# A change to a kernel

A Trainium2 kernel in raw Bass. Each change is traced through the code before it is run; then its result is given, and at the end why.

## The inputs

From the reference program:

~~~python
D_MODEL = 1024
BATCH = 1
SEQ = 512
DEPTH = 1
CHUNK = 64
N_HEADS = 8
HEAD_DIM = 64
D_ATTN = N_HEADS * HEAD_DIM
LEFT_CHUNKS = 8
BAND = (LEFT_CHUNKS + 1) * CHUNK
REL_CLIP = 128
N_REL = 2 * REL_CLIP + 1
D_CONV = D_MODEL // 2
CONV_W = 31
N_BRANCH = 2
D_IN = 2 * D_CONV + 3 * D_ATTN + N_BRANCH * D_MODEL
PEER_HEADS = 8
PEER_NKEYS = 128
PEER_N = PEER_NKEYS * PEER_NKEYS
PEER_DQ = 256
PEER_DH = PEER_DQ // 2
PEER_TOPK = 16
PEER_BLOCK = 128
EPS = 1e-6
NEG_INF = -1e30
kernel_name = 'hybrid_conv_chunkattn_peer_adaln'
_drawn_inputs = setup_inputs
def setup_inputs(seed: int = 0) -> dict:
    key = jax.random.key(seed)
    ks = jax.random.split(key, 24)
    f32 = jnp.float32
    def nrm(k, shape, scale):
        return jax.random.normal(k, shape, f32) * scale
    L, D = DEPTH, D_MODEL
    return {
        'x': nrm(ks[0], (BATCH, SEQ, D), 1.0),
        'c': nrm(ks[1], (BATCH, D), 1.0),
        'w_ada': nrm(ks[2], (L, D, 6 * D), 0.5 * D ** -0.5),
        'b_ada': nrm(ks[3], (L, 6 * D), 0.02),
        'norm1_g': 1.0 + nrm(ks[4], (L, D), 0.1),
        'norm2_g': 1.0 + nrm(ks[5], (L, D), 0.1),
        'w_in': nrm(ks[6], (L, D, D_IN), D ** -0.5),
        'conv_dw': nrm(ks[7], (L, CONV_W, D_CONV), CONV_W ** -0.5),
        'conv_b': nrm(ks[8], (L, D_CONV), 0.02),
        'conv_ln_g': 1.0 + nrm(ks[9], (L, D_CONV), 0.1),
        'conv_ln_b': nrm(ks[10], (L, D_CONV), 0.02),
        'w_conv_out': nrm(ks[11], (L, D_CONV, D), D_CONV ** -0.5),
        'q_norm_g': 1.0 + nrm(ks[12], (L, HEAD_DIM), 0.1),
        'k_norm_g': 1.0 + nrm(ks[13], (L, HEAD_DIM), 0.1),
        'rel_bias': nrm(ks[14], (L, N_HEADS, N_REL), 0.5),
        'w_attn_out': nrm(ks[15], (L, D_ATTN, D), D_ATTN ** -0.5),
        'w_out': nrm(ks[16], (L, D, D), D ** -0.5),
        'peer_wq': nrm(ks[17], (L, D, PEER_HEADS * PEER_DQ), D ** -0.5),
        'peer_keys': nrm(ks[18], (L, PEER_HEADS, 2, PEER_NKEYS, PEER_DH), PEER_DH ** -0.5),
        'peer_u': nrm(ks[19], (L, PEER_N, D), D ** -0.5),
        'peer_v': nrm(ks[20], (L, PEER_N, D), PEER_HEADS ** -0.5),
    }
def setup_inputs(seed=0):
    import zlib
    import numpy as np
    out = dict(_drawn_inputs(seed))
    spreads = {}
    factors = {'b_ada': 4.096,
     'norm1_g': 4.14,
     'norm2_g': 2.697,
     'conv_b': 8.0,
     'conv_ln_g': 4.216,
     'conv_ln_b': 23.077,
     'q_norm_g': 8.0,
     'k_norm_g': 8.0,
     'rel_bias': 4.995}
    for name, (base, spread) in spreads.items():
        noise = np.random.default_rng([zlib.crc32(name.encode()), seed]).standard_normal(out[name].shape)
        drawn = base * np.exp(spread * noise) if base else spread * noise
        out[name] = __import__('jax').numpy.asarray(drawn.astype(out[name].dtype))
    for name, factor in factors.items():
        out[name] = (out[name] * factor).astype(out[name].dtype)
    return out
~~~

## The kernel

This version passes the check below. Parts that the changes do not touch are left out, as marked.

~~~python
from contextlib import ExitStack
import numpy as np
import concourse.bass as bass
from concourse import mybir
ACT = mybir.ActivationFunctionType
ALU = mybir.AluOpType
AX = mybir.AxisListType
F32 = mybir.dt.float32
F32R = mybir.dt.float32r
U32 = mybir.dt.uint32
BF16 = mybir.dt.bfloat16
F16 = mybir.dt.float16
P = 128
T = 512
D = 1024
DC = D // P
TT = T // P
EPS = 1e-6
HEADS = 8
# ... lines 20 to 23 left out
PH = 8
TOPK = 16
# ... lines 26 to 28 left out
RING = 4
# ... lines 30 to 36 left out
GLU0, QK0, V0, MIX0 = 0, 8, 16, 20
# ... lines 38 to 41 left out
    if _m == GATES_FIRST - 1:
        MIX += [("out", _i) for _i in range(GATES_FIRST)]
    if _m >= GATES_FIRST:
        MIX += [("out", _m)]
Y_SUM, Y_SQ, Y_OUT = MIX0 + 7, MIX0 + 8, MIX0 + 2 * GATES_FIRST
WOUT0 = MIX0 + len(MIX)
WQ0 = WOUT0 + DC
# ... lines 49 to 55 stand in the diff
ND = T - P
DT = ND // P
GT = DT
PICKS = PH * TOPK
EARLY = 64
STEPS = SLABS - EARLY
CAND = ((0, 1, 16, 0), (1, 3, 8, 16), (4, 12, 4, 40))
# ... lines 63 to 71 left out
G_TURNS = ND // TURN_TOKENS
G_LAST = G_FIRST + G_TURNS * G_UNITS
POOL_FIRST, POOL_LAST = WQ0 + 2, FRONT + POOL_SLABS
assert G_LAST <= EARLY - 8 and G_UNITS % RING == 0
HB = 8
PARTS = 2
# ... lines 78 to 81 left out
FUSED = FRONT + EARLY
STEP0 = FUSED + 1
LAP = 4
# ... lines 85 to 94 left out
ADA = 6 * DC
# ... lines 96 to 101 left out
def block_program(nc, w_front, w_sh, w_ada, c_d, par_d, const_d, selt_d, x_d, toep_d, keys_d, u_d, v_d, u_rows_d, g_d, a_d, x2_d, out_d):
    ctx = ExitStack()
    with ctx:
        def sb(name, shape, dt=F32):
            return ctx.enter_context(nc.sbuf_tensor("sb_" + name, shape, dt))
        def sem(name):
            return ctx.enter_context(nc.semaphore(name))
        w_hi = sb("w_hi", [P, RING, 1024], F32R)
        w_lo = sb("w_lo", [P, RING, 1024], F32R)
        act_hi = sb("act_hi", [P, DC, T], F32R)
        act_lo = sb("act_lo", [P, DC, T], F32R)
        mix_hi = sb("mix_hi", [P, DC, T], F32R)
        mix_lo = sb("mix_lo", [P, DC, T], F32R)
# ... lines 115 to 122 left out
        mod = sb("mod", [P, ADA])
        small = sb("small", [P, 160])
        scr = sb("scr", [P, 13952])
        ident = const[:, 0:P]
# ... lines 127 to 140 left out
        vtok = at(0, [TT, 512])
        y = at(2048, [CC, T])
        U_W = TAPS - 1 + T
        u = at(4096, [CC, U_W])
        toep = at(6272, [2, T])
        toeps = [toep[:, 0, :], toep[:, 1, :], htok[:, 0:T], htok[:, T:2 * T]]
# ... lines 147 to 150 left out
        pt = at(r1, [2, TT, T])
        gate = at(r1, [DC, T])
        sq = at(11392, [2, T])
        rstd = at(12416, [T])
        cond = at(0, [1024])
        sqsum = (at(1024, [T]), at(10240, [T]))
        sh_w = at(2176, [DC, SH_ROW * P])
        sh_row = scr[0:1, 1536:1536 + SH_ROW * P]
        cond_col = small[:, 24:24 + DC]
        def sc(s):
            h, q = att(s)
            return at(11392 + h % 2 * (TT * (TT + 1) // 2 * P) + q * (q + 1) // 2 * P, [(q + 1) * P])
        tmp = at(12928, [2, T])
        scores = at(0, [TT, 2 * PH, NKEY])
        keys = at(8192, [2 * PH, NKEY])
        qf = at(10240, [2, T])
# ... lines 167 to 172 stand in the diff
        pos = wat(2560, 512).bitcast(U32).rearrange("p (t h k) -> p t h k", t=TT, h=PH)
        ijw = [at(o, [3, P]) for o in (12544, 11008)]
        rank = wat(3456, P).bitcast(BF16).rearrange("p (c k) -> p c k", c=2)
        ranku = wat(3712, 2 * P).bitcast(U32).rearrange("p (c k) -> p c k", c=2)
# ... lines 177 to 189 stand in the diff
        iota2 = at(13824, [P]).bitcast(F16).rearrange("p (o i b) -> p o i b", o=1, b=2)
        bw = scr[:, 11392:11392 + P * PARTS].bitcast(F16).rearrange("p (s n m t) -> p s n m t", s=2, m=PARTS, t=HB)
        ijb = scr[:, 10240:10624].bitcast(F16).rearrange("p (n m t) -> p n m t", m=2, t=HB)
        wt = at(10624, [ND])
        ga = at(11776, [2, ND])
        tiles = [[at((3 * s + k) * 4 * ND, [4 * ND]) for k in range(3)] for s in range(2)]
        g_old = [tiles[s][0].rearrange("p (n b t) -> p n b t", b=4, t=TB) for s in range(2)]
        g_new = [tiles[s][1].rearrange("p (n b t) -> p n b t", b=4, t=TB) for s in range(2)]
        a_old = [tiles[s][2].rearrange("p (b t) -> p b t", b=4) for s in range(2)]
        cf = at(9216, [2, ND])
        rows_a = x[:, :, :].rearrange("p (s a) t -> p s (a t)", s=4)
        rows_b = wide[:, :, :].rearrange("p (s a) t -> p s (a t)", s=4)
        acc = at(10240, [1024])
# ... lines 203 to 208 left out
        xend = at(0, [DC, T])
        oend = at(3 * 4 * ND, [DT, 1024])
# ... lines 211 to 223 left out
        bank = [ctx.enter_context(nc.psum_tensor(f"bank{b}", [P, 512], F32)) for b in range(8)]
# ... lines 225 to 228 left out
        UB = bank[4:8]
# ... lines 230 to 252 left out
        w_split = sem("w_split")
        w_used = sem("w_used")
# ... lines 255 to 264 left out
        a_pre = sem("a_pre")
        a_hi = sem("a_hi")
        a_lo = sem("a_lo")
        step = sem("step")
# ... lines 269 to 299 left out
        ijt_ok = sem("ijt_ok")
# ... lines 301 to 307 left out
        c_lo = sem("c_lo")
        ht_ok = sem("ht_ok")
        ht_cp = sem("ht_cp")
        x2_out = sem("x2_out")
        x2_in = sem("x2_in")
        idx_ok = sem("idx_ok")
        row_in = [sem(f"row_in{i}") for i in range(ROWS)]
        row_used = sem("row_used")
# ... lines 316 to 318 left out
        o_sum = sem("o_sum")
        o_cp = [sem(f"o_cp{i}") for i in range(2)]
        i2_ok = sem("i2_ok")
        t3_ok = sem("t3_ok")
        fin_ok = sem("fin_ok")
# ... lines 324 to 336 left out
        def _(sp):
            for i in range(2):
                half = slice(i * DC // 2, (i + 1) * DC // 2)
                sp.dma_start(x[:, half, :], x_d[half].rearrange("c p t -> p c t")).then_inc(x_in[i], 16)
            def load(n, slot, src):
                if not isinstance(n, int) or n >= RING:
                    sp.wait_ge(w_split, n - RING + 1)
# ... lines 344 to 371 left out
            load(FUSED, FUSED % RING, u_d[EARLY:EARLY + 1]).then_inc(w_in[FUSED % RING], 16)
            def tile_free(lap, first):
                if not first:
                    sp.wait_ge(c_mul, lap * (2 * LAP) - 2 * LAP)
# ... lines 376 to 382 left out
            def old_a(lap, s, first=False):
                tile_free(lap, first)
                for i in range(2):
                    sp.wait_ge(a_out[i], lap * (16 * LAP // 2) + 16 * LAP // 2)
                sp.dma_start(a_old[s], a_d[bass.ds(lap * LAP, LAP)].rearrange("a p t -> p a t")).then_inc(at_in[s], 16)
            def lap_loads(lap, s, first=False, last=False):
                def unit_load(c, src):
                    slot = (STEP0 + c) % RING
                    load(lap * (3 * LAP) + (STEP0 + c), slot, src).then_inc(w_in[slot], 16)
                for k in range(LAP):
# ... lines 393 to 398 left out
                    if first and k == 0:
                        for i in range(2):
                            sp.wait_ge(gw_out[i], 16 * ND // TB // 2)
# ... lines 402 to 406 left out
                    if k == 1 and last:
                        sp.wait_ge(c_mul, 2 * LAP * (LAPS - 1))
                        sp.wait_ge(x2_out, 16)
                        sp.dma_start(xend, x2_d.rearrange("c p t -> p c t")).then_inc(x2_in, 16)
# ... lines 411 to 416 left out
            for m in range(DC):
                sp.wait_ge(fin_ok, m + 1)
                sp.dma_start(out_d[m], xend[:, m, :]).then_inc(out_in[m % 2], 16)
# ... lines 420 to 422 left out
        def _(pool):
            pool.wait_ge(sh_sum, len(SH))
            nc.gpsimd.memset(u[:, :, 0:TAPS - 1], 0.0).then_inc(msk_ok, 1)
            for h in range(HEADS):
# ... lines 427 to 432 left out
                nc.gpsimd.memset(toeps[h % 4][0:CHUNK, T - CHUNK:T], MASKED).then_inc(msk_ok, 1)
            pool.wait_ge(o_ok, HEADS * TT)
# ... lines 435 to 440 left out
            def split_unit(n, slot):
                pool.wait_ge(w_round, n + 1)
                if isinstance(n, int):
                    pool.wait_ge(w_split, n)
                else:
                    pool.nop(nofuse=True)
                nc.gpsimd.tensor_tensor(w_lo[:, slot, :], stage[:, slot, :], w_hi[:, slot, :].bitcast(F32),
                                        ALU.subtract).then_inc(w_split, 1)
# ... lines 449 to 451 left out
            pool.dma_start(x2_d.rearrange("c p t -> p c t"), x[:, :, :]).then_inc(x2_out, 16)
# ... lines 453 to 455 left out
            pool.wait_ge(x2_out, 16)
# ... lines 457 to 462 left out
            for g in range(EARLY_DOTS):
                if g >= 3:
                    pool.wait_ge(row_used, g - 2)
                gather(EARLY_ROWS[g % 3], 0, g)
            n = 0
            for step_ in range(STEPS):
                for which in range(2):
                    for k in range(2):
                        pick = 2 * step_ + k + (0 if which else EARLY_DOTS)
                        if pick < PICKS:
                            if n >= ROWS:
                                pool.wait_ge(row_used, EARLY_DOTS + n - ROWS + 1)
                            elif n == 0:
                                pool.wait_ge(g_ok, ND // 4)
                            elif n == 1:
                                pool.wait_ge(row_used, EARLY_DOTS)
                            gather(n % ROWS, which, pick)
                            n += 1
        def round_unit(act, n, slot):
            act.wait_ge(w_in[slot], 16 * (n // RING + 1) if isinstance(n, int) else n[1])
            nn = n if isinstance(n, int) else n[0]
            if not isinstance(n, int) or n >= RING:
                act.wait_ge(w_used, nn - RING + 1)
            nc.scalar.activation(w_hi[:, slot, :], stage[:, slot, :], ACT.Copy).then_inc(w_round, 1)
        @block.scalar
        def _(act):
# ... lines 489 to 516 left out
            for i, (src, first, n) in enumerate(SH):
                act.wait_ge(sh_sum, i + 1)
                nc.scalar.activation(sh_row[:, first:first + n], src[0:1, 0:n], ACT.Copy).then_inc(sh_cp, 1)
# ... lines 520 to 522 left out
            nc.scalar.activation(mod[:, 0:SH_ROW], SHC[:, 0:SH_ROW], ACT.Copy).then_inc(sh_cp, 1)
# ... lines 524 to 539 left out
            def evac(n):
                pb = UB[n % 4][:, :]
                act.wait_ge(w_used, n + 1)
# ... lines 543 to 557 left out
            for tt in range(TT):
                if tt < TT - 1:
                    act.wait_ge(v_sum, tt + 1)
                else:
                    act.wait_ge(w_used, MIX0)
                nc.scalar.activation(vtok[:, tt, :], UB[tt][:, :], ACT.Copy).then_inc(v_ok, 1)
            for s in range(HEADS * TT + LAG + 1):
# ... lines 565 to 581 left out
                if r in (2 * TT, 4 * TT, 6 * TT):
                    pair = r // (2 * TT) - 1
                    act.wait_ge(o_ok, PAIR * (pair + 1))
                    nc.scalar.activation(mix_hi[:, CC + pair, :], UB[2 + pair % 2][:, :], ACT.Copy).then_inc(a_hi, 1)
                    hi += 1
            act.wait_ge(o_ok, HEADS * TT)
            nc.scalar.activation(mix_hi[:, CC + 3, :], UB[3][:, :], ACT.Copy).then_inc(a_hi, 1)
# ... lines 589 to 592 left out
            def mix_evac(n):
                kind = MIX[n - MIX0]
                if kind[0] == "gate":
                    _, m, br = kind
                    act.wait_ge(w_used, n + 1)
                    nc.scalar.activation(gate[:, m, :] if br else wide[:, m, :], UB[n % 4][:, :], ACT.Sigmoid).then_inc(sig_ok, 1)
            for n in range(MIX0, WOUT0):
# ... lines 600 to 609 left out
                if n == Y_OUT - 1:
                    for i in range(CC):
# ... lines 612 to 615 left out
                        nc.scalar.activation(mix_hi[:, i, :], y[:, i, :], ACT.Copy).then_inc(a_hi, 1)
                        hi += 1
            def merged_round(m):
                nonlocal hi
                if m == 0:
                    act.wait_ge(w_used, WOUT0 - 1)
# ... lines 622 to 637 left out
            for m in range(DC):
                norm_chunk(m, DC, small[:, 16 + m:17 + m], mod[:, 3 * DC + m:3 * DC + m + 1])
                if m in (5, DC - 1):
                    half = int(m == DC - 1)
                    act.wait_ge(ht_ok, 4 * half + 4)
                    nc.scalar.activation(htok[:, half * 512:half * 512 + 512], XB[half][:, :], ACT.Copy).then_inc(ht_cp, 1)
            def wq_evac(c):
                n = WQ0 + c
                act.wait_ge(w_used, n + 1)
                if c >= 2:
                    act.wait_ge(ks_ok, c - 1)
                nc.scalar.activation(qf[:, c % 2, :], UB[n % 4][:, :], ACT.Copy).then_inc(qf_ok, 1)
# ... lines 650 to 665 left out
            def slab(t, per, b, first=False):
                q = t * per + b
                if not first:
                    k = (b - 1) % 4
                    act.wait_ge(w_used, q + FRONT)
                    if not isinstance(q, int) or q >= 3:
                        act.wait_ge(a_out[k % 2], (t * (per // 2) + (b - 1) // 2) * 16)
                    nc.scalar.activation(ga[:, k % 2, :], UB[k][:, 0:ND], ACT.Gelu).then_inc(ge_ok, 1)
# ... lines 674 to 679 left out
            def list_copies(tt, pos):
                act.wait_ge(ijt_ok, tt + 1)
# ... lines 682 to 696 left out
            def g_turn(it, first):
                for b in range(G_UNITS):
# ... lines 699 to 701 left out
                    for j in [2 * n + k for n in share(TURN_BATCHES, b) for k in range(2)]:
                        part, o = divmod(4 * j, TB)
                        s = part % 2
                        if o == 0 and not (first and part < 2):
                            act.wait_ge(gw_out[s], it * (16 * TURN_TOKENS // TB // 2) + 16 * (part // 2))
# ... lines 707 to 717 left out
            def c_high(idx, pos, unit):
                act.wait_ge(c_mul, idx + 1)
                act.wait_ge(w_used, unit - 3 * LAP + 1)
                nc.scalar.activation(mix_hi[:, pos % C_RING, 0:ND], cf[:, pos % 2, :], ACT.Copy).then_inc(c_hi, 1)
            def gelu_new(q, par, unit):
                act.wait_ge(w_used, unit + 1)
                nc.scalar.activation(ga[:, par, :], bank[6 + par][:, 0:ND], ACT.Gelu).then_inc(ge_ok, 1)
            def gelu_dots(lap, par):
                act.wait_ge(row_used, lap_used(lap) + (2 * PICKS_LAP - 2))
# ... lines 727 to 729 left out
            act.wait_ge(row_used, EARLY_DOTS)
            nc.scalar.activation(g3[:, 0:EARLY_DOTS], dot_early, ACT.Gelu).then_inc(g8_ok, AHEAD_LAPS)
            act.wait_ge(a_out[0], 16 * EARLY // 2)
            gelu_new(EARLY, 0, FUSED)
            def lap_ops(j, off, dots=True, last=False):
# ... lines 735 to 740 left out
                for k in range(LAP):
                    idx = lap * (2 * LAP) + 2 * k
# ... lines 743 to 749 left out
                    if isinstance(lap, int) and lap == 0 and k == 0:
                        act.wait_ge(a_out[1], 16 * EARLY // 2)
                    else:
                        act.wait_ge(c_mul, idx)
# ... lines 754 to 762 left out
            for half in range(2):
                for tt in (0, 2):
                    act.wait_ge(o_sum, half * DT + tt + 1)
                    nc.scalar.activation(oend[:, tt, half * 512:half * 512 + 512], bank[half * DT + tt][:, :],
                                         ACT.Copy).then_inc(o_cp[half], 1)
        @block.vector
        def _(dve):
            count = {"step": 0}
            def link(ins):
                count["step"] += 1
                ins.then_inc(step, 1)
                dve.wait_ge(step, count["step"])
# ... lines 775 to 778 left out
            def split_unit(n, slot):
                dve.wait_ge(w_round, n + 1)
                nc.vector.tensor_tensor(w_lo[:, slot, :], stage[:, slot, :], w_hi[:, slot, :].bitcast(F32),
                                        ALU.subtract).then_inc(w_split, 1)
# ... lines 783 to 788 left out
            def ada_unit(n, src, by, arrived, value):
                dve.wait_ge(arrived, value)
                nc.vector.tensor_tensor_reduce(src, src, by, 1.0, 0.0, ALU.mult, ALU.add,
                                               mod[:, n:n + 1]).then_inc(ada_used, 1)
# ... lines 793 to 814 left out
            def norm_scale(width, beside=None):
                count["ms"] = count.get("ms", 0) + 1
                nc.vector.tensor_scalar(rstd, STAT[:, :], 1.0 / width, EPS, ALU.mult, ALU.add).then_inc(ms_ok, 1)
# ... lines 818 to 821 left out
            def normal(m):
                nc.vector.tensor_tensor(wide[:, m, :], x[:, m, :], rstd, ALU.mult).then_inc(n_pre, 1)
# ... lines 824 to 831 left out
            for m in range(DC + 1):
                if m < DC:
# ... lines 834 to 836 left out
                    nc.vector.scalar_tensor_tensor(out=small[:, 8 + m:9 + m], in0=mod[:, DC + m:DC + m + 1],
                                                   scalar=small[:, 48 + m:49 + m], in1=col("g1", m),
                                                   op0=ALU.add, op1=ALU.mult).then_inc(mod_ok, 1)
# ... lines 840 to 844 left out
            def conv(first, n):
                for k in range(first, min(first + n, CC * TAPS)):
# ... lines 847 to 853 left out
                    else:
                        dve.wait_ge(tap_ok, k - 1)
                        ins = nc.vector.scalar_tensor_tensor(out=y[:, i, :], in0=src, scalar=wt, in1=y[:, i, :],
# ... lines 857 to 860 left out
            for n in range(MIX0):
# ... lines 862 to 866 left out
                if 0 <= j < QK0 and j % 2 == 1:
                    i = j // 2
                    dve.wait_ge(w_used, j + 1)
                    dve.wait_ge(sig_ok, i + 1)
                    nc.vector.tensor_tensor(u[:, i, TAPS - 1:], tmp[:, i % 2, :], UB[j % 4][:, :],
                                            ALU.mult).then_inc(u_ok, 1)
# ... lines 873 to 879 left out
                if n > V0:
                    for m in range((n - V0 - 1) * 3, min((n - V0) * 3, 8)):
                        dve.wait_ge(rb_ok, m + 1)
                        dve.wait_ge(qk_ok, m + 1)
                        nc.vector.scalar_tensor_tensor(out=wide[:, m, :], in0=wide[:, m, :],
                                                       scalar=small[:, 40:41] if m < 4 else col("kg"),
                                                       in1=XB[m % 2][:, :], op0=ALU.mult, op1=ALU.mult
                                                       ).then_inc(qkn_ok, 1)
                if 4 <= n < MIX0 - 1:
                    done = conv(done, 6 if n < V0 else 5)
            def o_lo(pair):
                nonlocal lo
                dve.wait_ge(a_hi, lo + 1)
                nc.vector.tensor_tensor(mix_lo[:, CC + pair, :], UB[2 + pair % 2][:, :],
                                        mix_hi[:, CC + pair, :].bitcast(F32), ALU.subtract).then_inc(a_lo, 1)
                lo += 1
            for s in range(HEADS * TT + 3):
# ... lines 897 to 901 left out
                if s < HEADS * TT:
# ... lines 903 to 907 left out
                    dve.wait_ge(msk_ok, h + 2)
                    link(nc.vector.tensor_tensor_reduce(sc(s), SB[s % 4][:, 0:n],
                                                        toeps[h % 4][:, T - n:T], 1.0, LOWEST, ALU.add, ALU.max,
                                                        small[:, 112 + s % 8:113 + s % 8]))
                    nc.vector.tensor_scalar(small[:, 120 + s % 8:121 + s % 8], small[:, 112 + s % 8:113 + s % 8], -1.0,
                                            None, ALU.mult).then_inc(sb_ok, 1)
                if r >= 0:
# ... lines 915 to 922 stand in the diff
                n = MIX0 + MIX.index(("out", m))
                dve.wait_ge(w_used, n + 1)
                dve.wait_ge(sig_ok, CC + 2 * m + 2)
                a = mark(nc.vector.tensor_tensor(wide[:, m, :], wide[:, m, :], UB[n % 4][:, :], ALU.mult))
# ... lines 927 to 932 stand in the diff
                done = conv(done, 6)
            dve.wait_ge(tap_ok, CC * TAPS)
            nc.vector.memset(small[:, 60:61], 0.0).then_inc(conv_ok, 1)
            dve.wait_ge(y_sum, 1)
            link(nc.vector.tensor_scalar(rstd, XB[0][:, :], 1.0 / 512, None, ALU.mult))
            for i in range(CC):
                nc.vector.tensor_tensor(y[:, i, :], y[:, i, :], rstd, ALU.subtract).then_inc(y_ok, 1)
            split_unit(Y_SUM + 3, (Y_SUM + 3) % RING)
            dve.wait_ge(sq_used, 2 * DC + CC)
            norm_scale(512)
            for i in range(CC):
                nc.vector.tensor_tensor(y[:, i, :], y[:, i, :], rstd, ALU.mult).then_inc(y_nrm, 1)
            split_unit(Y_SQ + 3, (Y_SQ + 3) % RING)
            for i in range(CC):
                lo_part(mix_lo[:, i, :], y[:, i, :], mix_hi[:, i, :])
            ada_at = ADA_FIRST
            for n in range(Y_OUT, WOUT0):
                split_unit(n + 2, (n + 2) % RING)
                ada_rest(ada_at)
                ada_at += 1
                if MIX[n - 1 - MIX0][0] == "out":
                    merge(MIX[n - 1 - MIX0][1])
# ... lines 955 to 957 left out
            assert ada_at == ADA_FIRST + WOUT0 - MIX0 and Y_SQ + 3 == Y_OUT + 1
# ... lines 959 to 968 left out
            for n in range(WOUT0, WQ0 + 1):
# ... lines 970 to 973 left out
                if m >= 0:
                    dve.wait_ge(w_used, n)
                    nc.vector.scalar_tensor_tensor(out=x[:, m, :], in0=UB[(n - 1) % 4][:, :],
                                                   scalar=mod[:, 2 * DC + m:2 * DC + m + 1], in1=x[:, m, :],
                                                   op0=ALU.mult, op1=ALU.add).then_inc(x2_ok, 1)
# ... lines 979 to 1045 left out
            def indices(tt, piece):
                part, rest = ((0, 0), (0, 1), (0, 2), (0, 3), (1, 2), (1, 3), (2, 2))[piece]
                pv = pos[:, tt, :, :].rearrange("p h k -> p (h k)")
                if part == 0 and rest == 0:
# ... lines 1050 to 1052 left out
                    link(nc.vector.tensor_copy(sif.rearrange("p (two r h) -> p h two r", two=2, r=TOPK),
                                               si[:, tt, :, :].rearrange("p (h two) r -> p h two r", two=2)))
                    link(nc.vector.tensor_copy(ranks[:, 0:2, :], ranku))
                r8, r4, rp = ranks[:, 0, :], ranks[:, 1, :], ranks[:, 2, :]
                if part == 0 and rest == 1:
                    link(nc.vector.tensor_scalar(r8, r8, -1.0, 0.0, ALU.add, ALU.max))
                    link(nc.vector.scalar_tensor_tensor(out=r8, in0=r4, scalar=-6.0, in1=r8, op0=ALU.add, op1=ALU.max))
                    mark(nc.vector.tensor_scalar(rstart, r8, 8.0, 8.0, ALU.mult, ALU.add))
                    mark(nc.vector.tensor_scalar(rstart2, r8, 4.0, 24.0, ALU.mult, ALU.add))
                    by_pick = rank.rearrange("p c (k h) -> p c h k", h=PH)
                    link(nc.vector.tensor_copy(by_pick[:, 0, :, :], r8.rearrange("p (h k) -> p h k", h=PH)))
                    link(nc.vector.scalar_tensor_tensor(out=rstart, in0=r8, scalar=16.0, in1=rstart, op0=ALU.mult, op1=ALU.min))
                    link(nc.vector.tensor_tensor(rstart, rstart, rstart2, ALU.min))
                    link(nc.vector.tensor_tensor(by_pick[:, 1, :, :], rp.rearrange("p (h k) -> p h k", h=PH),
                                                 rstart.rearrange("p (h k) -> p h k", h=PH), ALU.subtract))
                    if tt >= 2:
                        dve.wait_ge(ijt_ok, tt - 1)
                if part < 2 and rest == 2:
                    link(nc.vector.tensor_tensor(rank_eq.rearrange("p (r c) -> p r c", c=P),
                                                 rank[:, part:part + 1, :].to_broadcast([P, TOPK, P]),
                                                 rank_of.rearrange("p (r c) -> p r c", c=P), ALU.is_equal))
                    six = sif.rearrange("p (two r o h) -> p two r o h", two=2, r=TOPK, o=1)[:, part, :, :, :]
# ... lines 1075 to 1092 stand in the diff
                    if tt == GT:
                        i3, j3 = ijw[tt % 2][:, 0, :], ijw[tt % 2][:, 1, :]
                        mark(nc.vector.scalar_tensor_tensor(out=idx3[:, 0, :], in0=i3, scalar=float(NKEY),
                                                            in1=j3, op0=ALU.mult, op1=ALU.add))
                        mark(nc.vector.scalar_tensor_tensor(out=idx3[:, 1, :], in0=j3, scalar=float(NKEY),
                                                            in1=i3, op0=ALU.mult, op1=ALU.add))
                        link(nc.vector.tensor_copy(w3, ijw[tt % 2][:, 2, :]))
                        nc.vector.memset(small[:, 61:62], 0.0).then_inc(idx_ok, 1)
            for h in range(PH):
                topk_pair([(0, h), (1, h)])
                if h % 2:
                    topk_pair([(2, h - 1), (2, h)])
            for h in range(0, PH, 2):
                topk_pair([(GT, h), (GT, h + 1)])
            for tt in range(TT):
# ... lines 1108 to 1113 stand in the diff
                indices(0, piece)
            def weight_parts(tt):
                dve.wait_ge(ijt_cp, 3 * tt + 3)
                t = wt[:, tt * P:(tt + 1) * P].rearrange("p (n t) -> p n t", t=HB)
                part = [bw[:, tt % 2, :, m, :] for m in range(PARTS)]
                link(nc.vector.tensor_scalar(part[0], t, GATE_UNIT, None, ALU.mult))
                link(nc.vector.scalar_tensor_tensor(out=part[1], in0=t, scalar=GATE_UNIT, in1=part[0],
                                                    op0=ALU.mult, op1=ALU.subtract))
            link(nc.vector.tensor_copy(iota2, iota.rearrange("p (o i b) -> p o i b", o=1, b=1).to_broadcast([P, 1, P, 2])))
            def hot_batch(it, n, first):
                s = n % 2
                if not (first and n < 2):
# ... lines 1126 to 1132 left out
                nc.vector.tensor_tensor(hot_w[:, s, :, :, :, :], hot_j,
                                        parts.rearrange("p (m a) o b -> p m a o b", m=PARTS).to_broadcast([P, PARTS, HB // 2, P, 2]), ALU.mult
                                        ).then_inc(hot_ok, 1)
            def dot(slot, turns, out):
                dve.wait_ge(row_in[slot], turns * 16)
                nc.vector.tensor_tensor_reduce(row(slot), row(slot), htok[:, :], 1.0, 0.0, ALU.mult, ALU.add,
                                               out).then_inc(row_used, 1)
            def accumulate(slot, turns, seen, k):
# ... lines 1141 to 1143 left out
                else:
                    dve.wait_ge(row_used, seen)
                nc.vector.scalar_tensor_tensor(out=acc, in0=row(slot), scalar=w8[:, k:k + 1], in1=acc,
                                               op0=ALU.mult, op1=ALU.add).then_inc(row_used, 1)
            def c_product(idx, pos, a, g):
                if not isinstance(idx, int) or idx >= 2:
                    dve.wait_ge(c_lo, idx - 1)
                nc.vector.tensor_tensor(cf[:, pos % 2, :].rearrange("p (n t) -> p n t", t=TB),
                                        a.rearrange("p (n t) -> p n t", t=TB), g, ALU.mult).then_inc(c_mul, 1)
            def c_low(idx, pos):
                dve.wait_ge(c_hi, idx + 1)
                nc.vector.tensor_tensor(mix_lo[:, pos % C_RING, 0:ND], cf[:, pos % 2, :],
                                        mix_hi[:, pos % C_RING, 0:ND].bitcast(F32), ALU.subtract).then_inc(c_lo, 1)
            def old_product(idx, pos, turns, s, k):
                dve.wait_ge(old_in[s], turns * 16)
                dve.wait_ge(at_in[s], turns * 16)
                c_product(idx, pos, a_old[s][:, k, :], g_old[s][:, :, k, :])
            def new_product(idx, pos, turns, s, k, gelus):
                dve.wait_ge(new_in[s], turns * 16)
                dve.wait_ge(ge_ok, gelus)
                c_product(idx, pos, ga[:, k % 2, :], g_new[s][:, :, k, :])
            dve.wait_ge(ht_cp, 2)
            def early_dot(g):
                dot(EARLY_ROWS[g % 3], g // 3 + 1, dot_early[:, g:g + 1])
            def g_turn(it, first):
                weight_parts(it)
                for b in range(G_UNITS):
                    split_unit(it * G_UNITS + (FRONT + G_FIRST + b + 2), (FRONT + G_FIRST + b + 2) % RING)
                    for n in share(TURN_BATCHES, b):
                        hot_batch(it, n, first)
                    if b in PIECE_UNITS:
                        indices(it + 1, PIECE_UNITS.index(b))
            dve.wait_ge(x2_out, 16)
            for n in (4, 5):
                split_unit(POOL_LAST + n, (POOL_LAST + n) % RING)
            for it in range(G_TURNS):
                g_turn(it, it == 0)
            for b in range(EARLY - G_LAST):
                split_unit(FRONT + G_LAST + b + 2, (FRONT + G_LAST + b + 2) % RING)
                if b < EARLY_DOTS:
                    early_dot(b)
            nc.vector.memset(acc, 0.0).then_inc(acc_zero, 1)
            split_unit(FUSED + 2, (FUSED + 2) % RING)
            old_product(0, 0, 1, 0, 0)
            c_low(0, 0)
            def lap_ops(j, off, dots=True, last=False):
                lap, s = j * 2 + off, off % 2
                turns, turns1 = j + (off // 2 + 1), j + ((off + 1) // 2 + 1)
                def split_at(c):
                    if not (last and c > 3 * LAP - 2):
                        split_unit(lap * (3 * LAP) + (STEP0 + c), (STEP0 + c) % RING)
                def add(k):
# ... lines 1196 to 1209 left out
                for k in range(LAP):
                    idx = lap * (2 * LAP) + 2 * k
                    split_at(3 * k + 2)
                    new_product(idx + 1, 2 * k + 1, turns, s, k, lap * LAP + (EARLY + k + 1))
                    take(2 * k)
                    split_at(3 * k + 3)
                    c_low(idx + 1, 2 * k + 1)
                    if not (last and k == LAP - 1):
                        if k < LAP - 1:
                            old_product(idx + 2, 2 * k + 2, turns, s, k + 1)
                        else:
                            old_product(idx + 2, 2 * k + 2, turns1, 1 - s, 0)
                    take(2 * k + 1)
                    split_at(3 * k + 4)
                    if not (last and k == LAP - 1):
                        c_low(idx + 2, 2 * k + 2)
                    if k == 0:
                        dve.wait_ge(g8_ok, lap + 1)
                        nc.vector.tensor_tensor(w8, w3[:, bass.ds(lap * PICKS_LAP, PICKS_LAP)],
                                                g3[:, bass.ds(lap * PICKS_LAP, PICKS_LAP)], ALU.mult
                                                ).then_inc(w8_ok, 1)
                        dve.wait_ge(w8_ok, lap + 1)
                    add(2 * k)
                    add(2 * k + 1)
            lap_ops(0, 0)
            with dve.Fori(0, DOT_LAPS // 2) as j:
                lap_ops(j, 1)
                lap_ops(j, 2)
            for lap in range(DOT_LAPS, LAPS):
                lap_ops(lap // 2, lap % 2, dots=False, last=(lap == LAPS - 1))
# ... lines 1240 to 1251 stand in the diff
            def sum_squares(m, n, lhs=None, out=None):
                nonlocal sums
                pe.wait_ge(sq_ok, sums + 1)
                nc.tensor.matmul(STAT[:, :] if out is None else out, ones if lhs is None else lhs,
                                 sq[:, sums % 2, :], start=(m == 0), stop=(m == n - 1)).then_inc(sq_used, 1)
                sums += 1
            def product(out, slot, dcs, rhs_hi, rhs_lo, col0=0, squares={}):
                for i, dc in enumerate(dcs):
                    for k in squares.get(i, ()):
                        sum_squares(k, CC)
                    w = slice(col0 + dc * P, col0 + (dc + 1) * P)
                    nc.tensor.matmul(out, w_hi[:, slot, w], rhs_hi[:, dc, :], start=(i == 0), stop=False)
                    nc.tensor.matmul(out, w_hi[:, slot, w], rhs_lo[:, dc, :], start=False, stop=False)
                    last = nc.tensor.matmul(out, w_lo[:, slot, w], rhs_hi[:, dc, :], start=False,
                                            stop=(i == len(dcs) - 1))
                return last
            def unit(n, squares={}):
                pe.wait_ge(w_split, n + 1)
                if n >= 4:
                    pe.wait_ge(*sums_read(n - 4))
                product(UB[n % 4][:, :], n % RING, range(DC), act_hi, act_lo, squares=squares).then_inc(w_used, 1)
            def chunk(n, width, dc, first_lo):
                pe.wait_ge(a_lo, first_lo + dc + 1)
                w = slice(dc * P, (dc + 1) * P)
                for j in range(n, n + width):
                    if dc == 0:
                        pe.wait_ge(w_split, j + 1)
# ... lines 1279 to 1284 left out
                    if dc == DC - 1:
                        last.then_inc(w_used, 1)
            def norm_sums(k):
# ... lines 1288 to 1291 left out
                pe.wait_ge(sq_ok, sums)
# ... lines 1293 to 1321 left out
            pe.wait_ge(w_split, MIX0)
# ... lines 1323 to 1330 left out
            for tt in range(TT):
# ... lines 1332 to 1344 left out
                else:
                    last.then_inc(w_used, RING)
# ... lines 1347 to 1358 left out
            def turned(r):
                pe.wait_ge(p_ok, r + 1)
                if r == 0:
                    pe.wait_ge(v_ok, TT)
# ... lines 1363 to 1387 left out
            pe.wait_ge(pt_ok, HEADS * TT)
            pe.wait_ge(sb_ok, HEADS * TT)
            def mix_unit(n):
# ... lines 1391 to 1397 left out
                pe.wait_ge(w_split, n + 1)
# ... lines 1399 to 1404 left out
                product(XB[m % 2][:, :], n % RING, range(CC, 2 * CC), mix_hi, mix_lo).then_inc(w_used, 1)
# ... lines 1406 to 1431 left out
            for m in range(DC + 2):
                if m < DC:
                    pe.wait_ge(a_pre, DC + m + 1)
                    nc.tensor.transpose(XB[m // 4][:, m % 4 * P:(m % 4 + 1) * P], wide[:, m, GT * P:(GT + 1) * P],
                                        ident).then_inc(ht_ok, 1)
# ... lines 1437 to 1440 left out
            for c in range(2, 2 * PH):
                unit(WQ0 + c)
                key_scores(c - 1)
            key_scores(2 * PH - 1)
            pe.wait_ge(sc_ok, 2 * PH)
            def slab(t, per, b):
                q = t * per + b
                pe.wait_ge(w_split, q + (FRONT + 1))
                if isinstance(q, int) and q < 4:
                    pe.wait_ge(*sums_read(FRONT - 4 + q))
                else:
                    pe.wait_ge(ge_ok, q - 3)
                product(UB[b % 4][:, 0:ND], b % RING, range(DC), act_hi[:, :, 0:ND], act_lo[:, :, 0:ND]
                        ).then_inc(w_used, 1)
            for q in range(4):
                slab(0, 4, q)
# ... lines 1457 to 1465 stand in the diff
            for q in range(LIST_SLAB // 4 * 4, G_FIRST + 1):
                if q == LIST_SLAB + 2:
                    pe.wait_ge(ijt_cp, 3)
                if q < G_FIRST:
                    slab(0, 4, q)
                if q == LIST_SLAB:
                    lists(0, q)
            def g_turn(it, first):
                for b in range(G_UNITS):
                    if b == LIST_UNIT + 2 and it + 1 < DT:
                        pe.wait_ge(ijt_cp, 3 * it + 6)
                    slab(it, G_UNITS, G_FIRST + b)
                    if b == LIST_UNIT and it + 1 < DT:
                        lists(it + 1, it * G_UNITS + G_FIRST + b)
                    for t in [n * HB + k for n in share(TURN_BATCHES, b) for k in range(HB)]:
                        j, n = t // 4, t // HB
                        if t % 4 == 0 and not (first and j < 4):
# ... lines 1483 to 1485 left out
                        for m in range(PARTS):
                            last = nc.tensor.matmul(bank[j % 4][:, (t % 4) * P:(t % 4 + 1) * P],
# ... lines 1488 to 1491 left out
                            last.then_inc(g_ok, 1)
            for it in range(G_TURNS):
                g_turn(it, it == 0)
            for q in range(G_LAST, EARLY):
                slab(0, 4, q)
            def new_slab(n, slot, par, gelus):
# ... lines 1498 to 1517 stand in the diff
                lap = j * 2 + off
# ... lines 1519 to 1541 stand in the diff
        k, n = w.shape
        return w.reshape(k // P, P, n // P, P).transpose(2, 1, 0, 3).reshape(n // P, P, k)
    def cols(v):
        return np.asarray(v).reshape(-1, P).T
    w = {k: np.asarray(v) for k, v in i.items()}
    w_in = units(w["w_in"][0])
    w_mix = np.concatenate([units(w["w_conv_out"][0]), units(w["w_attn_out"][0])], axis=2)
# ... lines 1549 to 1555 left out
    w_ada = w["w_ada"][0].T.reshape(ADA, P, D)
# ... lines 1557 to 1596 left out
~~~

## The check

Each version is built for the chip and then run in the instruction-level simulator with its race detector on. The run must end, and the outputs must be finite and agree with the reference within bounds. A version can fail by a data race, a semaphore race, a deadlock, NaN or inf, wrong values, a read of memory that it has not written, or a refusal by the build. The simulator fills memory that was never written with NaN and refuses most reads of bytes that still belong to an earlier tile.

## Change 1, to the kernel above

~~~diff
--- before.py
+++ after.py
@@ -49,7 +49,7 @@
 FRONT = WQ0 + 2 * PH
 SLABS = NKEY
 TB = 32
-AHEAD = (7, 11, 15)
+AHEAD = (HEADS * TT, HEADS * TT + 1, HEADS * TT + 2)
 LAG = 6
 PAIR = 2 * TT
 assert LAG == 6 and PAIR == 8
@@ -167,6 +167,7 @@
         wf = wide[:, :, :].rearrange("p a b -> p (a b)")
         def wat(off, n):
             return wf[:, off:off + n]
+        xf = x[:, :, :].rearrange("p a b -> p (a b)")
         sv = wat(0, 1024).rearrange("p (t c k) -> p t c k", t=TT, c=16)
         si = wat(1024, 1024).bitcast(U32).rearrange("p (t c k) -> p t c k", t=TT, c=16)
         top = wat(2048, 512).rearrange("p (t h k) -> p t h k", t=TT, h=PH)
@@ -177,13 +178,14 @@
         sif = at(12928, [P]).bitcast(BF16)
         rank_eq = scr[:, 8192:8192 + 1024].bitcast(BF16)
         rank_of = scr[:, 9216:9216 + 1024].bitcast(BF16)
+        ident16 = scr[:, 13056:13056 + P // 2].bitcast(BF16)
+        eights = xf[:, 2048:3072].bitcast(BF16).rearrange("p (c r k) -> p c r k", c=2, r=TOPK // 2)
         mr = at(12928, [2, NKEY])
         cand = at(13184, [2, CANDS])
         cand2 = at(13440, [2, CANDS])
         ranks = wat(3072, 3 * P).rearrange("p (c k) -> p c k", c=3)
         rstart, rstart2 = wat(3584, P), wat(3968, P)
         gb = at(0, [2, NKEY, TB])
-        xf = x[:, :, :].rearrange("p a b -> p (a b)")
         hot_ij = [v.bitcast(F16).rearrange("p (c a i b) -> p c a i b", c=2, a=HB // 2, b=2)
                   for v in (xf[:, 3072:4096], wat(0, 1024))]
         hot_w = xf[:, 0:1024 * PARTS].bitcast(F16).rearrange("p (s m a i b) -> p s m a i b", s=2, m=PARTS, a=HB // 2, b=2)
@@ -915,8 +917,6 @@
                     dve.wait_ge(ri_ok, r + 1)
                     nc.vector.tensor_scalar(sc(r), sc(r), small[:, 136 + r % 8:137 + r % 8],
                                             None, ALU.mult).then_inc(p_ok, 1)
-                if s in AHEAD:
-                    split_unit(MIX0 + AHEAD.index(s), (MIX0 + AHEAD.index(s)) % RING)
                 if s >= PAIR + 9 and (s - 9) % PAIR == 0:
                     o_lo((s - 9) // PAIR - 1)
             def merge(m):
@@ -927,6 +927,8 @@
                 b = mark(nc.vector.tensor_tensor(gate[:, m, :], gate[:, m, :], XB[m % 2][:, :], ALU.mult))
                 dve.wait_ge(step, b)
                 nc.vector.tensor_tensor(wide[:, m, :], wide[:, m, :], gate[:, m, :], ALU.add).then_inc(m_ok, 1)
+            for n in range(MIX0, MIX0 + len(AHEAD)):
+                split_unit(n, n % RING)
             o_lo(3)
             for n in range(MIX0, Y_SUM):
                 split_unit(n + 3, (n + 3) % RING)
@@ -1075,18 +1077,21 @@
                     by_head = rank_eq.rearrange("p (r k h) -> p r k h", r=TOPK, k=TOPK)
                     link(nc.vector.tensor_tensor(by_head, by_head, six.to_broadcast([P, TOPK, TOPK, PH]), ALU.mult))
                 if part < 2 and rest == 3:
-                    for n in (8, 4, 2):
-                        link(nc.vector.tensor_tensor(rank_eq[:, 0:n * P], rank_eq[:, 0:n * P],
-                                                     rank_eq[:, n * P:2 * n * P], ALU.add))
-                    link(nc.vector.tensor_tensor(ijw[tt % 2][:, part, :].rearrange("p (h k) -> p k h", h=PH),
-                                                 rank_eq[:, 0:P].rearrange("p (k h) -> p k h", h=PH),
-                                                 rank_eq[:, P:2 * P].rearrange("p (k h) -> p k h", h=PH), ALU.add))
+                    if tt >= 1 and part == 0:
+                        dve.wait_ge(ijt_ok, tt)
+                    sums = eights[:, part, :, :].rearrange("p r k -> p (r k)")
+                    link(nc.vector.tensor_tensor(sums, rank_eq[:, 0:8 * P], rank_eq[:, 8 * P:16 * P], ALU.add))
+                    if tt == GT:
+                        for n in (4, 2):
+                            link(nc.vector.tensor_tensor(sums[:, 0:n * P], sums[:, 0:n * P],
+                                                         sums[:, n * P:2 * n * P], ALU.add))
+                        link(nc.vector.tensor_tensor(ijw[tt % 2][:, part, :], sums[:, 0:P], sums[:, P:2 * P], ALU.add))
                 if part == 2:
                     dve.wait_ge(te_ok, tt + 1)
                     e = top[:, tt, :, :]
                     link(nc.vector.tensor_reduce(small[:, 64:72], e, AX.X, ALU.add))
                     link(nc.vector.reciprocal(small[:, 72:80], small[:, 64:72]))
-                    nc.vector.tensor_tensor(ijw[tt % 2][:, 2, :].rearrange("p (h k) -> p h k", h=PH), e,
+                    nc.vector.tensor_tensor(ijw[tt % 2][:, 2, :].rearrange("p (k h) -> p h k", h=PH), e,
                                             small[:, 72:80].rearrange("p (h o) -> p h o", o=1).to_broadcast(
                                                 [P, PH, TOPK]), ALU.mult).then_inc(ijw_ok, 1)
                     dve.wait_ge(ijw_ok, tt + 1)
@@ -1108,6 +1113,7 @@
                 below_top(tt)
             dve.wait_ge(ro_ok, 1)
             dve.wait_ge(w_split, POOL_LAST)
+            link(nc.vector.tensor_copy(ident16, ident))
             for piece in range(7):
                 if piece % 2 == 0:
                     split_unit(POOL_LAST + piece // 2, (POOL_LAST + piece // 2) % RING)
@@ -1240,12 +1246,13 @@
             for half in range(2):
                 dve.wait_ge(o_sum, half * DT + 2)
                 nc.vector.tensor_copy(oend[:, 1, half * 512:half * 512 + 512], bank[half * DT + 1][:, :]).then_inc(o_cp[half], 1)
-            dve.wait_ge(x2_in, 16)
-            for m in range(DC):
-                dve.wait_ge(t3_ok, m + 1)
-                nc.vector.scalar_tensor_tensor(out=xend[:, m, :], in0=bank[(m + 6) % 8][:, :],
-                                               scalar=mod[:, 5 * DC + m:5 * DC + m + 1], in1=xend[:, m, :],
-                                               op0=ALU.mult, op1=ALU.add).then_inc(fin_ok, 1)
+                if half == 0:
+                    dve.wait_ge(x2_in, 16)
+                for m in range(half * DC // 2, (half + 1) * DC // 2):
+                    dve.wait_ge(t3_ok, m + 1)
+                    nc.vector.scalar_tensor_tensor(out=xend[:, m, :], in0=bank[(m + 6) % 8][:, :],
+                                                   scalar=mod[:, 5 * DC + m:5 * DC + m + 1], in1=xend[:, m, :],
+                                                   op0=ALU.mult, op1=ALU.add).then_inc(fin_ok, 1)
         @block.tensor
         def _(pe):
             sums = 0
@@ -1457,9 +1464,11 @@
             def lists(tt, q):
                 pe.wait_ge(ijw_ok, tt + 1)
                 pe.wait_ge(ge_ok, q - 1)
-                for c in range(3):
-                    last = nc.tensor.transpose(UB[(q + 2) % 4][:, c * P:(c + 1) * P], ijw[tt % 2][:, c, :], ident)
-                last.then_inc(ijt_ok, 1)
+                for c in range(2):
+                    for r in range(TOPK // 2):
+                        nc.tensor.matmul(UB[(q + 2) % 4][:, c * P:(c + 1) * P], eights[:, c, r, :], ident16,
+                                         start=(r == 0), stop=(r == TOPK // 2 - 1))
+                nc.tensor.transpose(UB[(q + 2) % 4][:, 2 * P:3 * P], ijw[tt % 2][:, 2, :], ident).then_inc(ijt_ok, 1)
             with pe.Fori(1, LIST_SLAB // 4) as turn:
                 for b in range(4):
                     slab(turn, 4, b)
@@ -1498,20 +1507,42 @@
                 pe.wait_ge(w_split, n + 1)
                 pe.wait_ge(ge_ok, gelus)
                 product(bank[6 + par][:, 0:ND], slot, range(DC), act_hi[:, :, 0:ND], act_lo[:, :, 0:ND]).then_inc(w_used, 1)
-            def v_slab(n, slot, idx, c, first=False, final=False):
+            def v_half(slot, c, half, first=False, final=False):
+                w = slice(half * 512, half * 512 + 512)
+                for tt in range(DT):
+                    out, t = bank[half * DT + tt][:, :], slice(tt * P, (tt + 1) * P)
+                    nc.tensor.matmul(out, mix_hi[:, c, t], w_hi[:, slot, w], start=first, stop=False)
+                    nc.tensor.matmul(out, mix_hi[:, c, t], w_lo[:, slot, w], start=False, stop=False)
+                    last = nc.tensor.matmul(out, mix_lo[:, c, t], w_hi[:, slot, w], start=False, stop=final)
+                    if final:
+                        last.then_inc(o_sum, 1)
+                return last
+            def v_slab(n, slot, idx, c, first=False):
                 pe.wait_ge(w_split, n + 1)
                 pe.wait_ge(c_lo, idx + 1)
-                for half in range(2):
-                    w = slice(half * 512, half * 512 + 512)
-                    for tt in range(DT):
-                        out, t = bank[half * DT + tt][:, :], slice(tt * P, (tt + 1) * P)
-                        nc.tensor.matmul(out, mix_hi[:, c, t], w_hi[:, slot, w], start=first, stop=False)
-                        nc.tensor.matmul(out, mix_hi[:, c, t], w_lo[:, slot, w], start=False, stop=False)
-                        last = nc.tensor.matmul(out, mix_lo[:, c, t], w_hi[:, slot, w], start=False, stop=final)
-                        if final:
-                            last.then_inc(o_sum, 1)
-                if not final:
-                    last.then_inc(w_used, 1)
+                v_half(slot, c, 0, first)
+                v_half(slot, c, 1, first).then_inc(w_used, 1)
+            def turned_out(m):
+                out = bank[(m + 6) % 8]
+                for tt in range(DT):
+                    nc.tensor.transpose(out[:, tt * P:(tt + 1) * P], oend[:, tt, m * P:(m + 1) * P], ident)
+                nc.tensor.transpose(out[:, ND:T], acc[:, m * P:(m + 1) * P], ident).then_inc(t3_ok, 1)
+            def last_slabs(n, slots, idx, c):
+                pe.wait_ge(w_split, n + 1)
+                pe.wait_ge(c_lo, idx + 1)
+                v_half(slots[0], c, 0)
+                pe.wait_ge(w_split, n + 2)
+                pe.wait_ge(c_lo, idx + 2)
+                v_half(slots[1], c + 1, 0, final=True)
+                v_half(slots[0], c, 1)
+                pe.wait_ge(o_cp[0], DT)
+                pe.wait_ge(row_used, 2 * PICKS)
+                for m in range(DC // 2):
+                    turned_out(m)
+                v_half(slots[1], c + 1, 1, final=True)
+                pe.wait_ge(o_cp[1], DT)
+                for m in range(DC // 2, DC):
+                    turned_out(m)
             new_slab(FUSED, FUSED % RING, 0, EARLY - 1)
             pe.wait_ge(g_cp, ND // 4)
             def lap_ops(j, off, first=False, last=False):
@@ -1519,23 +1550,17 @@
                 for k in range(LAP):
                     idx, n = lap * (2 * LAP) + 2 * k, lap * (3 * LAP) + (STEP0 + 3 * k)
                     slot = (STEP0 + 3 * k) % RING
+                    if last and k == LAP - 1:
+                        last_slabs(n, (slot, (slot + 1) % RING), idx, 2 * k)
+                        break
                     v_slab(n, slot, idx, 2 * k, first=(first and k == 0))
-                    end = last and k == LAP - 1
-                    if not end:
-                        new_slab(n + 1, (slot + 1) % RING, (k + 1) % 2, lap * LAP + (EARLY + k))
-                    v_slab(n + (1 if end else 2), (slot + (1 if end else 2)) % RING, idx + 1, 2 * k + 1, final=end)
+                    new_slab(n + 1, (slot + 1) % RING, (k + 1) % 2, lap * LAP + (EARLY + k))
+                    v_slab(n + 2, (slot + 2) % RING, idx + 1, 2 * k + 1)
             lap_ops(0, 0, first=True)
             with pe.Fori(0, LAPS // 2 - 1) as j:
                 lap_ops(j, 1)
                 lap_ops(j, 2)
             lap_ops(LAPS // 2 - 1, 1, last=True)
-            pe.wait_ge(row_used, 2 * PICKS)
-            for m in range(DC):
-                pe.wait_ge(o_cp[m // 4], DT)
-                out = bank[(m + 6) % 8]
-                for tt in range(DT):
-                    nc.tensor.transpose(out[:, tt * P:(tt + 1) * P], oend[:, tt, m * P:(m + 1) * P], ident)
-                nc.tensor.transpose(out[:, ND:T], acc[:, m * P:(m + 1) * P], ident).then_inc(t3_ok, 1)
 def layouts(i):
     f = lambda a: np.ascontiguousarray(np.asarray(a))
     def units(w):
~~~

### Trace

1. Hunks in order.
- AHEAD moves from steps (7, 11, 15) to (32, 33, 34).
- `xf` is defined earlier, over the same bytes of `x`.
- New `ident16` covers scr words 13056..13120 as bf16. New `eights` covers `xf[:, 2048:3072]`, bf16 [2, 8, 128].
- DVE's ahead splits leave the attention loop and stand after it, before `o_lo(3)`.
- `indices` keeps eight partial sums in `eights`. Only tt == GT folds to `ijw`, now in (k h) order, and the weights follow that order.
- DVE copies `ident` to `ident16`.
- DVE's final adds are interleaved per half.
- `lists` becomes 2×8 accumulating bf16 matmuls plus one transpose.
- `v_slab` is split, and `last_slabs` and `turned_out` reorder the tail (banks 0–7; `o_sum`, `o_cp`, `t3_ok`, `w_used`).

2. Ahead splits. DVE's loop has s = 0..34 and ACT's has s = 0..38. The ACT lines that use AHEAD are left out; if they still round at s in AHEAD, units 20, 21, 22 are rounded at s = 32, 33, 34. Could DVE and ACT wait on each other there? DVE issues its last `p_ok` inside its loop, before `split_unit(20)` waits `w_round` 21, so ACT's late steps need nothing behind the new splits. At s = 33 DVE runs `o_lo(2)`, whose `a_hi` comes from r = 24 on ACT, which LAG 6 puts at s = 30, before the rounds. `o_lo(3)` comes after the splits, and ACT's last `a_hi` after its loop. The order of `w_split` stays 20, 21, 22, then `split_unit(n + 3)` from 23. No cycle appears.

3. `ident16` bytes. `sif` ends at 13056, `cand` starts at 13184 and `iota2` at 13824. `ijw[0]` is 12544..12928 and `ga` ends at 12544. `mr` = `at(12928, [2, NKEY])` spans 12928..13184, so it does cover `ident16`. `mr` belongs to the top-k work, which precedes `link(nc.vector.tensor_copy(ident16, ident))` on DVE. The link waits for completion, and PE then gets it through `ijw_ok`. Lines 203–208 could place other names here, and they are left out.

4. `lists` arithmetic. `eights[:, c, r, :]` is [128 tokens, 128 picks] bf16 as stationary, and `ident16` is [128, 128] bf16 moving. The output is [pick, token] fp32, 128 columns. r = 0 starts and r = 7 stops. Does c = 1's start damage c = 0? The PSUM page says `first_mm` clears bits, not data, over the bank; group c = 0 is finished by then, so its data stays. Each pick matches one rank, so the eight partials have one non-zero integer below 128, exact in bf16. MATMULs complete in program order, so `ijt_ok` on the final transpose covers all 17 instructions.

5. Pick order. `rank` is stored as (k h), and `by_head` reads "(r k h)", so `sums` is (k h). Weights now go to `ijw[..., 2, :]` viewed "(k h) -> h k", the same order. At GT, `idx3` and `w3` both take (k h). The folds are 8, then 4, 2, 1 blocks of 128: 1024→512→256→128, which is right.

6. Reuse of `eights` between turns. For tt = 1, `dve.wait_ge(ijt_ok, 1)` stands before part 0's write; for tt = 2 it is 2, and for tt = 3 it is 3. Is the wait satisfiable? `lists(tt - 1)` is issued before the PE turn in question, and `weight_parts(it)` already waits `ijt_cp` 3·it + 3. Part 1 lies behind the same wait. Readiness: `ijw_ok` tt + 1 follows the linked sums. The PE/DVE pair on these bytes is ordered both ways.

7. Other users of `xf[:, 2048:3072]`. `hot_w` takes 0:2048 and `hot_ij[0]` takes 3072:4096, so neither meets it. `rows_a` row 2 is exactly 2048:3072; the wait that holds the gathers is in left-out lines.
The remaining user is `x` itself, since chunks 4 and 5 of x2 lie at words 2048..3072. Pool issues `pool.dma_start(x2_d.rearrange("c p t -> p c t"), x[:, :, :]).then_inc(x2_out, 16)`, which reads those bytes. When may they be overwritten? The DMA page says only the full count shows completion. Passing code has `dve.wait_ge(x2_out, 16)` before the hot batches, the first overwriters of xf on DVE.

8. Where does the first write of `eights` stand against that wait? DVE's order is: `topk_pair`s, `below_top`, `dve.wait_ge(ro_ok, 1)`, `dve.wait_ge(w_split, POOL_LAST)`, the copy to `ident16`, then `for piece in range(7)` with `indices(0, piece)`. Piece 3 is (0, 3): for tt = 0 the new `ijt_ok` wait is skipped, and `link(nc.vector.tensor_tensor(sums, ...))` writes xf 2048..2560. Piece 5 writes 2560..3072. Only afterwards come `weight_parts`' definition, the `iota2` copy and, after the `g_turn` definition, `dve.wait_ge(x2_out, 16)`. The old code wrote these sums in place in `rank_eq` and into `ijw`, neither in `x`, so the late wait sufficed before.

9. Can an earlier wait carry `x2_out` to DVE? `w_split` POOL_LAST counts splits from Pool; its split loop is left out. Issuing the DMA before a split orders only the issue, not the landing. It would help if an increment DVE sees follows `pool.wait_ge(x2_out, 16)`. Among the printed lines after that wait stand only gathers, behind DVE's later work. The producer of `ro_ok` is left out, so an indirect order through it can be neither shown nor excluded. On the printed lines, the DMA's read of x chunks 4 and 5 and DVE's write have no ordering.

10. Tail. Last lap, k = 3: the waits are `w_split` n + 1, n + 2 and `c_lo` idx + 1, idx + 2. Half 0 fills banks 0–2 and gives `o_sum` 1..3; ACT copies tt 0 and 2, DVE tt 1, so `o_cp[0]` reaches 3. `turned_out(0..3)` uses banks 6, 7, 0, 1: 6 and 7 had their gelu reads finished before `c_lo`, and 0 and 1 were evacuated. Half 1 then completes banks 3–5, `o_sum` reaches 6 and `o_cp[1]` 3; m = 4..7 uses banks 2..5. DVE waits `t3_ok` 1..4 before its second half copy, and PE needs nothing from that copy until after its second half. Dropping unit n's `w_used` hurts no printed wait: the last round, n + 1, asks n − 2. `oend` overlaps `tiles[1]`, whose last product precedes `c_lo` idx + 2. The tail closes.

11. Weighing. Arithmetic, permutation, PSUM groups and the tail hold. The fault is `eights` placed in `x` and first written ahead of the `x2_out` wait. The DMA may well have landed by then, so values could be right, but a race detector goes by ordering. The forecast is a data race on `x` between the x2 store and `indices(0, 3)`, with the reservation that `ro_ok`'s unseen producer might close it.

Verdict before the run: it fails with a data race (chance of passing: 39 in 100).

### Result

The version failed with a data race.

~~~text
RaceCondition: Single-core race (core 0)
WRITE(sb_x) without proper synchronization with prior op READ(sb_x) that updates x2_out to 16, but this WRITE only waited on x2_out >= 0. The prior op is SDMA packets on SWDGE queue 0 (qPoolDynamic) engines 0,1,2,3,4,5,6,7,8,9,10,11,12,13,14,15 (#41 on engine 0).
Prior Instruction I-648 :  PL DMACopy wait:S[a_pre]>=16 out=[dt.float32@x2_scratch_set:[[512, 128], [65536, 8], [1, 512]]] in=[dt.float32@sb_x_set:[[4096, 128], [512, 8], [1, 512]]] queue=qPoolDynamic mode=Copy oob_is_err=True cce_op=AluOpType.bypass single_packet=False ant_dge_precooked=False  update:S[x2_out]+=16
Current Instruction I-5796 : DVE TensorTensor wait:S[step]>=655 out=[dt.bfloat16@sb_x_set+4096:[[8192, 128], [1, 1024]]] in=[dt.bfloat16@sb_scr_set+16384:[[27904, 128], [1, 1024]], dt.bfloat16@sb_scr_set+17408:[[27904, 128], [1, 1024]]] op=AluOpType.add  update:S[step]++1
~~~

## Trying a fix

Step 8 found this fault. I-5796 is the piece-3 sum for tt == 0, and it writes `eights` in `sb_x`. I-648 is the x2 store, whose read raises `x2_out` to 16. "Only waited on x2_out >= 0" excludes the indirect order that step 9 left open.

~~~diff
--- before.py
+++ after.py
@@ -1114,4 +1114,5 @@
             dve.wait_ge(ro_ok, 1)
             dve.wait_ge(w_split, POOL_LAST)
+            dve.wait_ge(x2_out, 16)
             link(nc.vector.tensor_copy(ident16, ident))
             for piece in range(7):
~~~

DVE now sees the full count of 16 before pieces 3 and 5 write `eights`, so the store has finished reading. The store waits only for `a_pre` 16 and Pool's earlier work, which likely needs none of DVE's later index work, so no cycle is expected. No count changes, and the old wait becomes redundant. The remaining risk is a race that this one hid, on `ident16`, `eights` or in the reordered tail, where left-out lines may matter. A pass is more likely than not. Chance of passing: 77 in 100.

The patched version passed the check.

The run confirms that no order between the store and the first write of `eights` was missing but this wait, and that nothing before it starves the store; that Pool's earlier work does not need DVE's later work was a guess at left-out lines. The patch cures the fault and keeps every hunk. It orders more than the fault needs: the `ident16` copy, pieces 0 to 2 and the two splits among them now wait too. The patched version was not run on a chip.

## Why change 1 failed

The deciding rule is on the DMA page of the Trainium skill: only the full completion count shows that a DMA is finished. Before the change the index sums stayed in `rank_eq` and `ijw`, outside `x`, so the late wait preceded the hot batches, the first printed DVE writes that reuse `x`. A chip shares the hazard: a store still reading could put index sums into x2, which `xend` later loads. Whether the store is still running by then on a chip was not tested.

The trace in hindsight. Step 8 and what step 7 says of the store decided it, and both hold.

Step 9 says that after Pool's wait "stand only gathers, behind DVE's later work". Gathers g = 0, 1, 2 carry no printed wait on DVE's work, since `row_used` is asked only `if g >= 3`. The conclusion holds, because DVE's only printed wait on `row_in` stands in the later `dot`.

Step 7 says that the wait that holds the gathers is in left-out lines. For the gathers of the `STEPS` loop one is printed: `pool.wait_ge(g_ok, ND // 4)` at n = 0.

Step 4 says the partials "have one non-zero integer"; index 0 is possible, and a pick's rank lies in only one of the eight, so each has at most one.

Steps 2, 3 and 9 rested partly on left-out lines. The result settles step 9's doubt: neither `ro_ok` nor `w_split` carried the order. No second fault was named, and the patched version passes with the other hunks unchanged, though no run tested any of them alone.

To carry over. When a change moves a scratch buffer into a tensor that a DMA is still storing, find the first write under the new name and check that this write, and not merely the older users of that space, is ordered after that DMA's full count. A wait on the writing engine gives that order, and so does a wait there for an increment that another engine makes after it has waited for the full count.
